# A change to a kernel

A Trainium2 kernel in raw Bass. Each change is traced through the code before it is run; then its result is given, and at the end why.

## The inputs

From the reference program:

~~~python
D_MODEL = 1024
BATCH = 1
SEQ = 1024
DEPTH = 1
DEC_BATCH = 1
DEC_SEQ = 64
PAST_LEN = 1024
CHUNK = 64
Q_BLOCK = 128
H_A = 8
DH_A = 64
H_B = 4
DH_B = 64
DV_B = 2 * DH_B
W_A = H_A * DH_A
W_B = H_B * DV_B
D_FF = 2816
CONV_W = 3
EPS = 1e-6
LAYER_IDX = 1
LAMBDA_INIT = 0.8 - 0.6 * math.exp(-0.3 * (LAYER_IDX - 1))
ALIBI_SLOPES = np.array([2.0 ** (-8.0 * (i + 1) / H_B) for i in range(H_B)], dtype=np.float32)
SPLIT_POINTS = [W_A, 2 * W_A, 3 * W_A, 3 * W_A + H_A,
                3 * W_A + H_A + W_B, 3 * W_A + H_A + 2 * W_B, 3 * W_A + H_A + 3 * W_B,
                3 * W_A + H_A + 3 * W_B + D_MODEL]
N_IN = 3 * W_A + H_A + 3 * W_B + 2 * D_MODEL
kernel_name = 'hybrid_fox_diff_convffn_stream_step'
_drawn_inputs = setup_inputs
def setup_inputs(seed: int = 0) -> dict:
    key = jax.random.key(seed)
    keys = jax.random.split(key, 28)
    def n(i, shape, scale):
        return scale * jax.random.normal(keys[i], shape, jnp.float32)
    return {
        'x_prompt': n(0, (BATCH, SEQ, D_MODEL), 1.0),
        'x_sample': n(1, (DEC_BATCH, DEC_SEQ, D_MODEL), 1.0),
        'cache_a_k': n(2, (DEC_BATCH, PAST_LEN, H_A, DH_A), 1.0),
        'cache_a_v': n(3, (DEC_BATCH, PAST_LEN, H_A, DH_A), 1.0),
        'cache_a_logf': jax.nn.log_sigmoid(2.0 + n(4, (DEC_BATCH, PAST_LEN, H_A), 1.0)),
        'cache_b_k': n(5, (DEC_BATCH, PAST_LEN, H_B, 2, DH_B), 1.0),
        'cache_b_v': n(6, (DEC_BATCH, PAST_LEN, H_B, DV_B), 1.0),
        'state_ffn_conv': n(7, (DEC_BATCH, CONV_W - 1, 2 * D_FF), 1.0),
        'g_attn': 1.0 + n(8, (D_MODEL,), 0.1),
        'w_in': n(9, (D_MODEL, N_IN), D_MODEL ** -0.5),
        'b_f': 2.0 + n(10, (H_A,), 0.5),
        'qn_a': 1.0 + n(11, (DH_A,), 0.1),
        'kn_a': 1.0 + n(12, (DH_A,), 0.1),
        'qn_b': 1.0 + n(13, (DH_B,), 0.1),
        'kn_b': 1.0 + n(14, (DH_B,), 0.1),
        'lambda_q1': n(15, (DH_B,), 0.1),
        'lambda_k1': n(16, (DH_B,), 0.1),
        'lambda_q2': n(17, (DH_B,), 0.1),
        'lambda_k2': n(18, (DH_B,), 0.1),
        'subln_b': 1.0 + n(19, (DV_B,), 0.1),
        'w_oa': n(20, (W_A, D_MODEL), W_A ** -0.5),
        'w_ob': n(21, (W_B, D_MODEL), W_B ** -0.5),
        'w_out': n(22, (D_MODEL, D_MODEL), D_MODEL ** -0.5),
        'g_ffn': 1.0 + n(23, (D_MODEL,), 0.1),
        'w_up': n(24, (D_MODEL, 2 * D_FF), D_MODEL ** -0.5),
        'conv_w': n(25, (CONV_W, 2 * D_FF), CONV_W ** -0.5),
        'conv_b': n(26, (2 * D_FF,), 0.01),
        'w_down': n(27, (D_FF, D_MODEL), D_FF ** -0.5),
    }
def setup_inputs(seed=0):
    import zlib
    import numpy as np
    out = dict(_drawn_inputs(seed))
    spreads = {}
    factors = {'cache_a_logf': 4.407, 'qn_a': 3.28, 'lambda_k2': 4.028, 'conv_b': 8.0}
    for name, (base, spread) in spreads.items():
        noise = np.random.default_rng([zlib.crc32(name.encode()), seed]).standard_normal(out[name].shape)
        drawn = base * np.exp(spread * noise) if base else spread * noise
        out[name] = __import__('jax').numpy.asarray(drawn.astype(out[name].dtype))
    for name, factor in factors.items():
        out[name] = (out[name] * factor).astype(out[name].dtype)
    return out
~~~

## The kernel

This version passes the check below. Parts that the changes do not touch are left out, as marked.

~~~python
import math
from contextlib import ExitStack
import concourse.bass as bass
from concourse import mybir
F32 = mybir.dt.float32
F32R = mybir.dt.float32r
F16 = mybir.dt.float16
BF16 = mybir.dt.bfloat16
I32 = mybir.dt.int32
ALU = mybir.AluOpType
ACT = mybir.ActivationFunctionType
AX = mybir.AxisListType.X
P = 128
D = 1024
T_P = 1024
T_S = 64
T = T_P + T_S
PAST = 1024
KB = D // P
# ... lines 20 to 32 left out
CHUNKS = [(0, 364), (364, 364), (728, 360)]
# ... lines 34 to 37 left out
UNITS = 8
# ... lines 39 to 41 left out
PROLOGUE_PLAN = ["F0", "Q0", "F1", "Q1", "F2", ("WP", 2), ("WS", 2), ("W", "K"), "Q2", ("CLOG",), ("FORGET",),
                 "K0", "K1", "K2", ("W", "V"), "SQ0", "SQ1", "SQ2", "SK0", "SK1", "SK2", "KC0", "KC1",
                 ("WA", 0), ("WA", 1), ("X", 0), "V0", ("X", 1), "V1", ("NORM",), ("X", 2), "V2", ("VA",), ("X", 3),
                 "VT0", "VT1", "VT2", "VS0", ("VB",), ("X", 4), ("X", 5), ("X", 6), ("X", 7), ("WP", 3), ("WS", 3), ("SCALE",),
                 ("SPLIT", 0, 1), "KT0", "KT1", "KT2", ("WFIRST",), ("SPLIT", 2)]
AHEAD = 4
# ... lines 48 to 56 stand in the diff
                 (1, 1): ["CS0", "SQ1"], (2, 0): ["V2"], (2, 1): ["SQ2"],
                 (3, 0): ["K0"], (3, 1): ["K1", "SK0"], (4, 0): ["K2", "SK1"],
                 (4, 1): ["SK2", "VT0"], (5, 0): ["VT1", "VT2"], (5, 1): ["G00"], (6, 0): ["VS0"],
                 (6, 1): ["G01"], (7, 0): ["G02"], (7, 1): ["KC0"],
# ... lines 61 to 73 stand in the diff
    acts, pending = [], []
    plan = [("GS",)]
    def jobs(slot):
        for n in slots.get(slot, []):
            if isinstance(n, tuple):
                plan.append(n)
                continue
# ... lines 81 to 144 left out
        if not nxt and n in MERGE_WEIGHTS_AT:
# ... lines 146 to 154 left out
    if nxt:
        plan.append(("H", "FIRST"))
        plan.append(("L", "FIRST"))
    jobs("end")
    if nxt:
        plan.append(("SPLIT", 2))
    assert not pending and not acts
# ... lines 162 to 168 stand in the diff
    job, item, exp, grp = {}, {}, {}, {}
    for it in plan:
        if it[0] == "J":
            job[it[1]] = len(job) + 1
        elif it[0] == "S":
            i, c = it[1:]
            for m in range(2):
                item[i, c, m] = len(item) + 1
        elif it[0] == "E":
            for m in range(2):
                exp[it[1], m] = len(exp) + 1
        elif it[0] == "T":
            grp[it[1:]] = len(grp) + 1
    assert len(item) == ITEMS and len(exp) == 2 * NT
    return job, item, exp, grp
# ... lines 184 to 188 left out
def build(nc, ins, outs):
# ... lines 190 to 202 left out
    gate_scr = nc.dram_tensor("gate_scr", (16, P, T), F32).ap()
# ... lines 204 to 252 left out
    banks = [pb(f"bank{i}", [P, 512]) for i in range(2)]
# ... lines 254 to 315 left out
    gate_st = [zv, sqq]
# ... lines 317 to 322 left out
    wsp3 = [[sb3(f"w3_{'hl'[h]}{s}", [P, KB, P], F32R) for h in range(2)] for s in range(2)]
# ... lines 324 to 326 left out
    ms = [sb3m(f"m_{'hl'[h]}", [P, KB, T], F32R) for h in range(2)]
# ... lines 328 to 369 left out
    S = {n: sem(n) for n in names}
    def wait(e, name, value):
        if isinstance(value, int) and value <= 0:
            return
        e.wait_ge(S[name], value)
    def hold(e, name, value, own):
        if isinstance(value, int) and value <= 0:
# ... lines 377 to 396 stand in the diff
            self.p0 = u * 18
            self.g0 = u * 18 if kind == "A" else u * 9 + 36
        def turn(self, i):
            return TILES.index(i) % 2
        def buffer(self, i, m):
            return (self.grp[i, m] - 1) % 2
# ... lines 403 to 405 left out
        def turned_after(self, i, m):
            g = self.grp[i, m]
            before = {n: t for t, n in self.grp.items()}.get(g - 1)
            return 2 if i <= 3 and before[0] <= 3 else 1
        def batch(self, late):
            return self.u * 2 + (4 + late)
# ... lines 412 to 419 stand in the diff
            body(Unit(u, "A" if u < 4 else "B", u < 7))
    block = ctx.enter_context(nc.Block())
    @block.sync
    def _(sp):
        def load_w(home, src):
            sp.dma_start(wraw[home], src).then_inc(S[f"wraw_s{home}"], 16)
        for name, c in (("F", Z_F), ("Q", Z_QA)):
            load_w(PROLOGUE_BLOCKS[name][2], w_in_v[:, :, c:c + P])
        x_rows = x_p.rearrange("o (t p) d -> (o p) t d", p=P)
        for g, (a, b) in enumerate(((0, 1), (1, 3), (3, 6), (6, 8))):
            sp.dma_start(x_tm[:, a:b, :], x_rows[:, a:b, :]).then_inc(S[f"ld_t{g}"], 16)
        sp.dma_start(x_tm[0:T_S, 8, :], x_s[0]).then_inc(S["ld_t3"], 16)
        for name, c in (("K", Z_KA), ("V", Z_VA)):
            load_w(PROLOGUE_BLOCKS[name][2], w_in_v[:, :, c:c + P])
        def spread_roots(count, n):
            sp.wait_ge(S["pj_d"], count)
            sp.dma_start(ms_scr[0:2], sqq[0:2, :]).then_inc(S["ms_o"], 16)
            sp.dma_start(ms_scr[2:4], sqk[0:2, :]).then_inc(S["ms_o"], 16)
            sp.wait_ge(S["ms_o"], n * 32 + 32)
            sp.dma_start(meansq[:], ms_scr.rearrange("r t -> (r t)").rearrange("(p c) -> p c", p=P)
                         ).then_inc(S["ms_i"], 16)
            sp.wait_ge(S["rt_d"], n + 1)
            sp.dma_start(rt_scr.rearrange("r t -> (r t)").rearrange("(p c) -> p c", p=P), root[:]
                         ).then_inc(S["rt_o"], 16)
            sp.wait_ge(S["rt_o"], n * 16 + 16)
# ... lines 445 to 448 left out
        sp.wait_ge(S["wl_d"], 2)
# ... lines 450 to 452 left out
        sp.wait_ge(S["wl_d"], 4)
# ... lines 454 to 463 left out
        def body(U):
# ... lines 465 to 467 left out
            sp.wait_ge(S["wl_d"], U.block("K") - 5)
            load_w(HOME["K"], after_next("K", U.u, U.next_kind == "B"))
            for g, name in enumerate(("G0", "G1")):
                sp.wait_ge(S["wl_d"], U.block(name) - 5)
                load_w(HOME[name], gv[U.u][g])
            spread_roots(U.j0 + U.job["SK2"], U.u + 1)
            fixed = isinstance(U.u, int)
            for g, name in enumerate(("Q", "V")):
                sp.wait_ge(S["wl_d"], U.block(name))
                load_w(HOME[name], gv[7][g] if fixed and U.u == 6 else
# ... lines 478 to 484 stand in the diff
        for s in range(2):
            sp.dma_start(wraw3[s][:, 0:4, :], oa[0][s]).then_inc(S[f"w3_s{s}"], 16)
            sp.dma_start(wraw3[s][:, 4:8, :], ob[0][s]).then_inc(S[f"w3_s{s}"], 16)
        with sp.Fori(1, 4) as i:
            for s in range(2):
                sp.wait_ge(S["w3l"], i * 2 + (s - 1))
                sp.dma_start(wraw3[s][:, 0:4, :], oa[i][s]).then_inc(S[f"w3_s{s}"], 16)
                sp.dma_start(wraw3[s][:, 4:8, :], ob[i][s]).then_inc(S[f"w3_s{s}"], 16)
        with sp.Fori(4, 8) as i:
            for s in range(2):
                sp.wait_ge(S["w3l"], i * 2 + (s - 1))
                sp.dma_start(wraw3[s][:], wo[i - 4][s]).then_inc(S[f"w3_s{s}"], 16)
# ... lines 497 to 499 left out
        for ng in GROUPS:
            with sp.Fori(0, ng) as i:
                for s in range(2):
                    sp.wait_ge(S["w3l"], i * 2 + (2 * base + s - 1))
                    sp.dma_start(wraw3[s][:], up[i + f0][s]).then_inc(S[f"w3_s{s}"], 16)
            base += ng
            with sp.Fori(0, 4) as i:
                for s in range(2):
                    sp.wait_ge(S["w3l"], i * 2 + (2 * base + s - 1))
                    sp.dma_start(wraw3[s][:, 0:ng, :], dn[i][s][:, f0:f0 + ng, :]).then_inc(S[f"w3_s{s}"], 16)
# ... lines 510 to 512 left out
    def _(pool):
# ... lines 514 to 529 left out
        for i in range(6):
            src = [conv_w[0], conv_w[1], conv_w[2], conv_b, st_conv[0, 0], st_conv[0, 1]][i]
            pool.dma_start(rows[:, i, :], src.rearrange("(b c) -> b c", c=P)).then_inc(S["ld_vec"], 16)
# ... lines 533 to 550 left out
        def load_kc(to, un):
            pool.dma_start(kc_tm[:], heads(c_ak if to == "A" else c_bk, 8)[un]).then_inc(S["ld_kc"], 16)
# ... lines 553 to 573 left out
        def body(U):
            u, loc = U.u, (U.u if U.kind == "A" else U.u - 4)
            if U.nxt:
                nk = U.next_kind
                un = (0 if nk != U.kind else loc + 1)
                hold(pool, "pj_f", U.j0, "hold_pool")
                load_kc(nk, un)
            hold(pool, "norm_d", u + 1, "hold_pool")
            pool.dma_start(vc_raw, heads(c_av if U.kind == "A" else c_bv, 8)[loc]).then_inc(S["ld_vc"], 16)
            if U.nxt:
                store_kv("v", nk, un, v_tm, U.j0 + U.job["VT2"])
                store_kv("k", nk, un, k_tm, U.j0 + U.job["KT2"])
# ... lines 586 to 607 stand in the diff
                pool.dma_start(gates[g][:], gate_scr[g * KB + fb]).then_inc(S["ld_g"], 16)
        pool.wait_ge(S["mg_f"], 3 * KB)
        pool.wait_ge(S["gmul"], 3 * KB)
        pool.wait_ge(S["m_l"], 3 * KB)
        pool.memset(ones4[:], 1.0 / D).then_inc(S["on4"], 1)
        for fb in range(KB):
# ... lines 614 to 630 left out
    def _(pe):
        def mm(out, w, x, first, last, **kw):
            return pe.matmul(out, w, x, start=first, stop=last, **kw)
        def split_product(out, ws, xs, kblocks, tok, lo=0, hi=None):
            steps = [(k, ab) for k in kblocks for ab in PASSES]
            for i in range(lo, len(steps) if hi is None else hi):
                k, (a, b) = steps[i]
                r = mm(out, ws[a][:, k, :], xs[b][:, k, tok], i == 0, i == len(steps) - 1)
            return r
# ... lines 640 to 643 left out
        def proj(bank, block_no, slot, c, lo, hi):
            if c == 0 and lo == 0:
                pe.wait_ge(S["wl_d"], block_no)
            c0, m = CHUNKS[c]
            return split_product(bank[:, 0:m], wsp[slot], xn, range(KB), slice(c0, c0 + m), lo, hi)
        def transposed(bank, src, tiles, tail_rows=T_S):
            for j, t in enumerate(tiles):
                n = T_S if t == 8 else P
                r = pe.transpose(bank[0:n, P * j:P * j + P], src[:, P * t:P * t + n], ident[:])
            return r
        def job(name, n, idx, base_of, U=None, lo=0, hi=None):
            bank = bank_of(idx, U)
            if lo == 0:
                wait(pe, "pj_d", n - 2)
                for x in range(2):
# ... lines 659 to 665 stand in the diff
                    no, slot, _ = PROLOGUE_BLOCKS[kind]
                else:
                    no, slot = U.block(kind), SLOT[kind]
                r = proj(bank, no, slot, c, lo, hi)
                if hi is not None:
                    return
            elif kind in ("SQ", "SK"):
                pe.wait_ge(S["pj_d"], base_of(f"{kind[1]}{c}"))
                if U is None and name == "SQ0":
                    pe.wait_ge(S["cst"], 5)
                c0, m = CHUNKS[c]
                sq = sqq if kind == "SQ" else sqk
                r = mm(bank[0:2, 0:m], half_ones[:, 0:P:DH], sq[:, c0:c0 + m], True, True)
            elif kind == "VT":
                pe.wait_ge(S["pj_d"], base_of("V2"))
                r = transposed(bank, zv, TGROUPS[c])
            elif kind in ("VS", "CS"):
                if kind == "VS":
                    pe.wait_ge(S["va_d"], 1 if U is None else U.u + 2)
# ... lines 685 to 687 left out
            elif kind == "KT":
                pe.wait_ge(S["norm_d"], 1 if U is None else U.u + 2)
                r = transposed(bank, zk, TGROUPS[c])
            elif kind == "KC":
                pe.wait_ge(S["ld_kc"], 16 if U is None else U.u * 16 + 32)
# ... lines 693 to 701 left out
            r.then_inc(S["pj_f"], 1)
        def normalised(t):
            pe.wait_ge(S["xh_d"], t + 1)
            wait(pe, "xl_s", t - 1)
# ... lines 706 to 771 left out
        def body(U):
# ... lines 773 to 775 left out
            for it in U.plan:
# ... lines 777 to 779 left out
                if it[0] in ("HALF", "J"):
                    idx = U.job[it[1]]
# ... lines 782 to 784 left out
                elif it[0] == "S":
# ... lines 786 to 796 left out
                    src, at, q0 = (ks, k0, P * i) if i < 8 else (kcs, k0, T - P) if k0 < PAST else (ks, T_P, T - P)
# ... lines 798 to 809 left out
                elif it[0] == "T":
                    i, m = it[1:]
                    g = U.g0 + U.grp[i, m]
                    if U.kind == "A":
                        pe.wait_ge(S["p_d"], U.p0 + U.exp[i, m])
                    else:
                        pe.wait_ge(S["cb_d"], U.grp[i, m] + (U.u * 9 - 36))
# ... lines 817 to 820 left out
                    src, out = sc[U.turn(i)][m], U.turned(i, m)
# ... lines 822 to 830 left out
                elif it[0] == "WP" and it[1]:
                    pe.wait_ge(S["tl_d"], U.g0 + len(U.grp))
# ... lines 833 to 837 left out
                elif it[0] == "AV":
# ... lines 839 to 854 left out
                    for tb, (src, kb, nk) in enumerate(parts):
                        last = tb == len(parts) - 1
# ... lines 857 to 861 left out
        def branch(s, x, tok, g, begin=False):
# ... lines 863 to 871 left out
        def merge(i):
            for s in range(2):
# ... lines 874 to 879 left out
                for c, (c0, m) in enumerate(CHUNKS):
# ... lines 881 to 884 left out
                    tok = slice(c0, c0 + m)
                    if not begin or c == 2:
                        branch(s, x, tok, 0)
                    branch(s, x, tok, 1, begin and c == 0).then_inc(S["mg_f"], 1)
        pe.wait_ge(S["o_d"], 108)
# ... lines 890 to 897 stand in the diff
                for part in range(2):
                    r = mm(sums_out[c], ones_r[:], sq4s[fb % 2][part][:, c0:c0 + n],
                           fb == 0 and part == 0, fb == KB - 1 and part == 1)
            r.then_inc(S["ms4_f"], 1)
        def spread_peaks(out, n, number):
            pe.wait_ge(S["fp_d"], number)
            mm(out, ones_b[:], peak_b[:, n:n + 1], True, True).then_inc(S["fp_f"], 1)
        for fb in range(KB):
            pe.wait_ge(S["w3l"], KB + fb + 1)
            for c, (c0, m) in enumerate(CHUNKS):
                j = 3 * fb + c
                if fb >= 6 and c == 2:
# ... lines 910 to 916 stand in the diff
        spread_peaks(psS[:, 2:3], 2, 3)
        blk, f0 = 2 * KB, 0
        for gi, ng in enumerate(GROUPS):
            pe.wait_ge(S["dn_free"], 24 * gi + 3)
            def up(i, h, more):
                pe.wait_ge(S["w3l"], i * 2 + (blk + h + 1))
                for c, (c0, m) in enumerate(CHUNKS):
# ... lines 924 to 994 left out
    def _(act):
# ... lines 996 to 1001 left out
        def w_high(slot, home, batch, sem_name=None, value=None):
            if sem_name:
                act.wait_ge(S[sem_name], value)
            act.wait_ge(S["ws_d"], batch * 4 - 1)
            copy(wsp[slot][0][:], wraw[home], scale=w_scale[:, home:home + 1]).then_inc(S["wh_d"], 1)
        def evacuate(name, n, idx, base_of, U=None):
            bank = bank_of(idx, U)
# ... lines 1009 to 1018 stand in the diff
                if c == 0:
                    act.wait_ge(S["ld_small"], 16 * 14)
                r = act.activation(fz[:, tok], bank[0:H_A, 0:m], ACT.Identity, bias=bf_t, scale=inverse[0:H_A, :])
            elif kind in ("Q", "K"):
                z, q = (zq, sqq) if kind == "Q" else (zk, sqk)
                if c == 0 and U is not None:
                    act.wait_ge(S["spl_d"], U.u * 3 + 3)
                    if kind == "Q":
                        wait(act, "st_g1", U.u * 16)
# ... lines 1028 to 1031 left out
            elif kind == "V":
                if c == 0 and U is not None:
                    wait(act, "st_g0", U.u * 16)
                r = copy(zv[:, tok], src, scale=inverse)
            elif kind in ("SQ", "SK"):
                c0, m = CHUNKS[c]
# ... lines 1038 to 1054 left out
            elif kind in ("VS", "CS"):
                if U is not None:
                    act.wait_ge(S["vb_d" if kind == "CS" else "cb2_d"], U.u + 1)
                r = copy(peaks[:], bank[:, 0:P])
            elif kind == "KC":
                if U is not None:
                    act.wait_ge(S["s_f"], U.s0 + U.item[8, 2, 1])
# ... lines 1062 to 1072 stand in the diff
                    act.wait_ge(S[f"st_g{g}"], U.u * 16)
                if c == 0 and U.nxt:
                    act.wait_ge(S["norm_d"] if g == 1 else S["va_d"], U.u + 2)
                if c == 0 and g == 0 and not U.nxt:
                    act.wait_ge(S["gh2_d"], 1)
                if not U.nxt:
                    inverse = last_inv[:, g:g + 1]
# ... lines 1080 to 1090 left out
            r.then_inc(S["pj_d"], 1)
        def norm_roots(U=None):
            act.wait_ge(S["ms_i"], 16 if U is None else U.u * 16 + 32)
            act.activation(root[:], meansq[:], ACT.Sqrt, bias=eps_t).then_inc(S["sq_rt"], 1)
        def split_qkv(U=None, parts=(0, 1, 2)):
            if U is None:
                if 0 in parts:
                    act.wait_ge(S["norm_d"], 1)
                    act.wait_ge(S["xT_f"], KB)
                else:
                    act.wait_ge(S["pj_d"], J1["VT2"])
                    act.wait_ge(S["vpad"], 2)
            else:
                if 0 in parts:
                    act.wait_ge(S["norm_d"], U.u + 2)
                    act.wait_ge(S["s_f"], U.s0 + ITEMS)
                else:
                    act.wait_ge(S["av_f"], U.g0 + (18 if U.kind == "A" else 9))
                    act.wait_ge(S["pj_d"], U.j0 + U.job["VT2"])
            for part in parts:
                if part == 2:
                    act.wait_ge(S["vb_d"], 1 if U is None else U.u + 2)
                    copy(v_hl[:, 0:8, 0, :], v_tm[:, 0:8, :], scale=v_scale).then_inc(S["sph_d"], 1)
# ... lines 1114 to 1116 left out
        def square(t):
# ... lines 1118 to 1120 left out
            wait(act, "sq_d", t - 1)
# ... lines 1122 to 1128 left out
        def x_high(t):
            n = T_S if t == 8 else P
            src = (psS if t % 2 else psT)[:, 0:KB * n].rearrange("p (k c) -> p k c", c=n)
            act.wait_ge(S["ms_f"], t + 1)
            copy(xn[0][:, :, P * t:P * t + n], src).then_inc(S["xh_s"], 1)
# ... lines 1134 to 1164 left out
        for it in PROLOGUE_PLAN:
# ... lines 1166 to 1179 left out
            elif it[0] == "FORGET":
                act.wait_ge(S["lam_v"], 3)
                act.activation(lamt[:, 130:132], lamt[:, 128:130], ACT.Exp).then_inc(S["lam_a"], 1)
                act.wait_ge(S["pj_d"], J1["F2"])
                act.activation(fa[:], fz[:], ACT.Abs).then_inc(S["fz_e"], 1)
                act.wait_ge(S["fz_e"], 1)
                act.activation(fa[:], fa[:], ACT.Exp, scale=-1.0).then_inc(S["fz_e"], 1)
# ... lines 1187 to 1197 left out
        def body(U):
            u = U.u
            for it in U.plan:
                if it[0] == "J":
                    idx = U.job[it[1]]
                    evacuate(it[1], U.j0 + idx, idx, lambda name: U.j0 + U.job[name], U)
                elif it[0] == "VC":
                    act.wait_ge(S["ld_vc"], u * 16 + 16)
                    wait(act, "av_f", U.g0)
                    act.wait_ge(S["cb2_d"], u + 1)
                    copy(vc_hl[:, :, 0, :], vc_raw, scale=c_scale)
                    copy(v_hl[:, 8, 0, :], v_tm[:, 8, :], scale=c_scale).then_inc(S["vch_d"], 1)
                elif it[0] == "E":
                    i, = it[1:]
                    c, n, x = len(KEY_CHUNKS[i]) - 1, keys_of(i), U.turn(i)
                    for m in range(2):
                        low = 6 * x + 3 * m + c
                        act.wait_ge(S["s_d"], U.s0 + U.item[i, c, m])
# ... lines 1216 to 1226 left out
                elif it[0] == "SQO":
# ... lines 1228 to 1231 left out
                        act.wait_ge(S["iv_d"], u + 1)
                    else:
                        act.wait_ge(S["om_d"], g - 1 + (u * 9 - 36))
                    act.activation(junk[:], o_tm[:, i, :], ACT.Square, scale=c_inv if i == 8 else o_inv,
                                   accum_out=sumsq[:, i:i + 1]).then_inc(S["om_d"], 1)
# ... lines 1237 to 1243 stand in the diff
                elif it[0] == "SPLIT":
                    split_qkv(U, it[1:])
                    if 2 in it[1:] and U.kind == "A" and U.next_kind == "B":
                        act.wait_ge(S["dst"], 1)
                        act.activation(dist, dist_i, ACT.Abs).then_inc(S["dst_a"], 1)
                elif it[0] == "OFIN" and U.kind == "B":
                    act.wait_ge(S["ssq_d"], u - 3)
                    act.activation(rsub, sumsq, ACT.Sqrt, bias=eps_t, scale=1.0 / P).then_inc(S["rs_d"], 1)
# ... lines 1252 to 1256 left out
                elif it[0] == "OS":
                    if it[1] == 0:
                        act.wait_ge(S["s_f"], U.s0 + ITEMS)
                        act.wait_ge(S["av_f"], U.g0 + U.grp[8, 0])
                    out_high(it[1])
        def w3_high(s, loaded, sem_name, value):
            act.wait_ge(S[f"w3_s{s}"], loaded)
            wait(act, sem_name, value)
            copy(wsp3[s][0][:], wraw3[s][:]).then_inc(S["w3h"], 1)
# ... lines 1266 to 1278 stand in the diff
            for s in range(2):
                for c, (c0, m) in enumerate(CHUNKS):
                    j, x = i * 6 + (3 * s + c), (3 * s + c) % 2
                    act.wait_ge(S["mg_d"], j + 1)
                    if isinstance(i, int) and j == 0:
                        act.wait_ge(S["ol_d"], UNITS)
                    copy(ms[0][:, i * 2 + s, c0:c0 + m], mt[x][0][:, 0:m], scale=0.5).then_inc(S["m_h"], 1)
# ... lines 1286 to 1292 left out
        copy(ones_r[:], ones4[:]).then_inc(S["ones_d"], 1)
        def square4(fb):
            act.wait_ge(S["x1_d"], 3 * fb + 3)
            wait(act, "ms4_f", fb - 1)
# ... lines 1297 to 1299 left out
        def up_high(s):
            copy(w_f[s][0], wraw3[s][:], scale=f_scale[:, s:s + 1]).then_inc(S["w3h"], 1)
        for fb in range(KB):
# ... lines 1303 to 1306 left out
            else:
                act.wait_ge(S["wo_f"], 3 * fb + 3)
# ... lines 1309 to 1312 left out
        for k in range(KB):
            copy(x2s[0][:, k, :], x1[:, k, :], scale=x_gain[:, k:k + 1]).then_inc(S["x2h"], 1)
# ... lines 1315 to 1317 left out
        for c, (c0, n) in enumerate(CHUNKS):
            act.activation(rstd4[:, c0:c0 + n], sums_out[c], ACT.Sqrt, bias=eps_t).then_inc(S["sqrt4"], 1)
# ... lines 1320 to 1323 left out
        for gi, ng in enumerate(GROUPS):
            if gi:
                act.wait_ge(S["dn_f"], 24 * gi)
            def pair_of(i, more):
                for h in range(2):
# ... lines 1329 to 1343 left out
                    else:
                        copy(wsp3[h][0][:], wraw3[h][:]).then_inc(S["w3h"], 1)
# ... lines 1346 to 1361 left out
            def down(i):
                for s in range(2):
                    if not (final and isinstance(i, int) and i == 3):
# ... lines 1365 to 1369 left out
                        else:
                            copy(wsp3[s][0][:], wraw3[s][:]).then_inc(S["w3h"], 1)
                    if final:
                        wait(act, f"y_o{s}", i * 32)
# ... lines 1374 to 1393 left out
    def _(dve):
# ... lines 1395 to 1407 left out
        def w_low(slot, home, number):
            dve.wait_ge(S["wh_d"], number)
            scaled_rest(wsp[slot][1][:], wraw[home], w_scale[:, home:home + 1], wsp[slot][0][:]).then_inc(S["wl_d"], 1)
        def w_peak(home, loaded):
            dve.wait_ge(S[f"wraw_s{home}"], loaded * 16)
# ... lines 1413 to 1441 left out
        def x_scaled(t):
            n = T_S if t == 8 else P
            wait(dve, "ms_f", t - 2)
            dve.scalar_tensor_tensor(xs_t[t % 3][0:n], x_tm[0:n, t, :], x_rs[0:n, t:t + 1], gain_b[0:n],
                                     ALU.mult, ALU.mult).then_inc(S["xh_d"], 1)
        def x_low(t):
            n = T_S if t == 8 else P
            src = (psS if t % 2 else psT)[:, 0:KB * n].rearrange("p (k c) -> p k c", c=n)
            high, low = (h[:, :, P * t:P * t + n] for h in xn)
            dve.wait_ge(S["xh_s"], t + 1)
            scaled_rest(low, src, 1.0, high).then_inc(S["xl_s"], 1)
# ... lines 1453 to 1486 left out
        def invert_roots(U=None):
            dve.wait_ge(S["sq_rt"], 1 if U is None else U.u + 2)
            dve.reciprocal(root[:], root[:]).then_inc(S["rt_d"], 1)
        def normalize(U=None):
            kind = "A" if U is None else U.next_kind
            dve.wait_ge(S["rt_i"], 64 if U is None else U.u * 64 + 128)
            for z, q, g in ((zq, sqq, gq_a if kind == "A" else gq_b), (zk, sqk, gk_a if kind == "A" else gk_b)):
                r = dve.scalar_tensor_tensor(z[:], z[:], g, q[:], ALU.mult, ALU.mult)
            r.then_inc(S["norm_d"], 1)
        def split_qkv(U=None, parts=(0, 1, 2)):
# ... lines 1497 to 1504 left out
        def scale_of(found, scale, inverse, n0, p_inverse):
# ... lines 1506 to 1514 left out
            return dve.tensor_scalar(inverse, inverse, p_inverse, None, ALU.mult).then_inc(S[found], 1)
        def peak_of_v(U=None):
            dve.wait_ge(S["pj_d"], J1["V2"] if U is None else U.j0 + U.job["V2"])
            dve.tensor_reduce(out=v_peak, in_=zv[:, 0:T_P], axis=AX, op=ALU.max,
                              apply_absolute_value=True).then_inc(S["va_d"], 1)
        def scale_v(U=None):
            dve.wait_ge(S["pj_d"], J1["VS0"] if U is None else U.j0 + U.job["VS0"])
            to_b = U is not None and U.next_kind == "B"
            scale_of("vb_d", v_scale, v_inv, 0 if U is None else U.u * 8 + 8, p_inv_b if to_b else 1.0 / P_SCALE)
        def cached_k_low(n, bank, c):
            dve.wait_ge(S["pj_d"], n)
# ... lines 1526 to 1583 left out
        def body(U):
# ... lines 1585 to 1587 left out
            for it in U.plan:
                if it[0] == "J" and it[1][:2] == "KC":
                    idx = U.job[it[1]]
                    cached_k_low(U.j0 + idx, bank_of(idx, U), int(it[1][2]))
                elif it[0] == "GS":
                    dve.wait_ge(S["pj_d"], U.j0)
# ... lines 1594 to 1611 left out
                elif it[0] == "CB":
                    dve.wait_ge(S["pj_d"], U.j0 + U.job["CS0"])
# ... lines 1614 to 1627 left out
                elif it[0] == "S":
# ... lines 1629 to 1631 left out
                    for m in range(2):
# ... lines 1633 to 1640 left out
                        if c:
                            dve.wait_ge(S["s_d"], U.s0 + U.item[i, c - 1, m])
# ... lines 1643 to 1648 left out
                elif it[0] == "C":
                    i, n = it[1], keys_of(it[1])
                    c = U.grp[i, 0]
                    dve.wait_ge(S["p_d"], U.p0 + U.exp[i, 1])
# ... lines 1653 to 1673 left out
                elif it[0] == "AV":
# ... lines 1675 to 1677 left out
                    if U.grp[i, m] == 1 and (not isinstance(u, int) or u > 0):
                        dve.wait_ge(S["pj_f"], U.j0)
# ... lines 1680 to 1727 left out
        def w3_low(s, number):
            dve.wait_ge(S["w3h"], number)
            rest(wsp3[s][1][:], wraw3[s][:], wsp3[s][0][:]).then_inc(S["w3l"], 1)
# ... lines 1731 to 1779 left out
        for fb in range(KB):
# ... lines 1781 to 1831 left out
        for gi, ng in enumerate(GROUPS):
            def pair_of(i, more, later):
                dve.wait_ge(S["fi_d"], i + (f0 + 1))
                for h in range(2):
                    dve.wait_ge(S["u_free"], i * 2 + (2 * f0 + h + 1))
                    inv = f_inv[:, h:h + 1]
                    for c, (c0, m) in enumerate(CHUNKS):
                        x = 3 * h + c
                        dve.wait_ge(S["up_f"], i * 6 + (6 * f0 + x + 1))
                        src = ring_u[x]
# ... lines 1842 to 1955 left out
~~~

## The check

Each version is built for the chip and then run in the instruction-level simulator with its race detector on. The run must end, and the outputs must be finite and agree with the reference within bounds. A version can fail by a data race, a semaphore race, a deadlock, NaN or inf, wrong values, a read of memory that it has not written, or a refusal by the build. The simulator fills memory that was never written with NaN and refuses most reads of bytes that still belong to an earlier tile.

## Change 1, to the kernel above

~~~diff
--- before.py
+++ after.py
@@ -48,9 +48,9 @@
 PROLOGUE_JOBS = [x for x in PROLOGUE_PLAN if isinstance(x, str)]
 PROLOGUE_BLOCKS = {"F": (1, 1, 1), "Q": (2, 0, 0), "K": (3, 1, 2), "V": (4, 0, 3), "FIRST": (5, 0, 0)}
 BATCHES = {"late": (0, 2), "early": (2, 5)}
-MERGE_WEIGHTS_AT = (6, 7)
+MERGE_WEIGHTS_AT = (5, 6)
 LOW_AT = [3, 4, 5, 6, 7, 2, 1, 0]
-def unit_plan(kind, nxt, short=False):
+def unit_plan(kind, nxt):
     if nxt:
         slots = {"first": [("WA", 2), "Q0"], "second": [("WA", 3), ("WA", 4), "Q1", ("WP", 0)],
                  "third": [("WS", 0), "Q2"], (0, 0): ["V0"], (0, 1): ["SQ0"], (1, 0): ["V1"],
@@ -61,13 +61,12 @@
                  (8, 0): ["G10", "KC1", "KT0", "KT1", "KT2", ("WA", 0), ("WA", 1)],
                  (8, 1): ["G11", ("WP", 1), ("WS", 1)],
                  "end": ["G12", "OT0", "OT1", "OT2"]}
-        if short:
-            slots.update({(6, 1): [], (7, 0): ["G01"], (8, 0): ["KC1", "KT0", "KT1", "KT2", ("WA", 0), ("WA", 1)], (8, 1): ["G02", ("WP", 1), ("WS", 1)], "end": ["OT0", "OT1", "OT2"]})
     else:
-        slots = {"first": ["G20"], "second": ["G21"], "third": ["G22"], (0, 0): ["G00"], (1, 0): ["G01"], (1, 1): ["CS0"], (2, 0): ["G02"], (3, 0): ["G10"], (4, 0): ["G11", "G12"], "end": ["OT0", "OT1", "OT2"]}
+        slots = {"first": ["G00"], "second": ["G01"], "third": ["G02"], (0, 0): ["G10"], (1, 0): ["G11"], (1, 1): ["CS0"],
+                 (2, 0): ["G12"], "end": ["OT0", "OT1", "OT2"]}
     at_once = {"CS0": [("CB",)]}
     then = {"CS0": [("VC",)], **({"VT2": [("ROOT",)]} if nxt else {})}
-    later = {"VS0": [("VB",)], "CS0": [("VCL",)], **({"V2": [("VA",)], "VT2": [("RD",)], "G01" if short else "G02": [("SCALE",)]} if nxt else {})}
+    later = {"VS0": [("VB",)], "CS0": [("VCL",)], **({"V2": [("VA",)], "VT2": [("RD",)], "G02": [("SCALE",)]} if nxt else {})}
     for a, b in WEIGHTS_AFTER[nxt].items():
         then[a] = then.get(a, []) + [("H", b)]
         later[a] = later.get(a, []) + [("L", b)]
@@ -162,7 +161,7 @@
     return plan
 WEIGHTS_AFTER = {True: {"Q0": "V", "V1": "K", "K2": "G0", "G01": "G1"}, False: {"G00": "G1"}}
 BLOCKS = {True: ["Q", "V", "K", "G0", "G1"], False: ["G0", "G1"]}
-SLOT = {"FIRST": 0, "Q": 0, "V": 1, "K": 0, "G0": 0, "G1": 1, "G2": 1}
+SLOT = {"FIRST": 0, "Q": 0, "V": 1, "K": 0, "G0": 0, "G1": 1}
 HOME = {"FIRST": 0, "Q": 0, "V": 1, "K": 2, "G0": 3, "G1": 4}
 LAST_HOME = {"G0": 0, "G1": 1}
 def plan_index(plan):
@@ -377,20 +376,21 @@
             return
         e.wait_ge(S[name], value)
         e.sem_inc(S[own], 1)
-    PLANS = [unit_plan("A" if u < 4 else "B", u < 7, u == 6) for u in range(UNITS)]
-    INDEX = [plan_index(p) for p in PLANS]
+    PLANS = {(k, n): unit_plan(k, n) for k, n in (("A", True), ("B", True), ("B", False))}
+    INDEX = {kn: plan_index(p) for kn, p in PLANS.items()}
     JOBS1 = PROLOGUE_JOBS
-    J_START = [len(JOBS1) + sum(len(INDEX[v][0]) for v in range(u)) for u in range(UNITS)]
+    J_PRO, J_UNIT = len(JOBS1), len(INDEX["A", True][0])
+    assert J_UNIT % 2 == 0 and J_UNIT == len(INDEX["B", True][0])
     J1 = {n: i + 1 for i, n in enumerate(JOBS1)}
     def bank_of(idx, U):
-        return banks[(idx - 1 + (0 if U is None else U.j0)) % 2]
+        return banks[(idx - 1 + (0 if U is None else J_PRO)) % 2]
     class Unit:
         def __init__(self, u, kind, nxt):
             self.u, self.kind, self.nxt = u, kind, nxt
-            self.plan = PLANS[u]
-            self.job, self.item, self.exp, self.grp = INDEX[u]
+            self.plan = PLANS[kind, nxt]
+            self.job, self.item, self.exp, self.grp = INDEX[kind, nxt]
             self.next_kind = None if not nxt else ("B" if kind == "B" or (isinstance(u, int) and u == 3) else "A")
-            self.j0 = J_START[u]
+            self.j0 = u * J_UNIT + J_PRO
             self.w0 = u * 5 + 4
             self.home = HOME if nxt else LAST_HOME
             self.s0 = u * ITEMS
@@ -412,8 +412,6 @@
         def scaled(self, name):
             return self.batch(1 if name == "FIRST" else 0 if self.nxt and name != "V" else -1)
         def block(self, name):
-            if name == "G2":
-                return self.w0
             return self.w0 + (6 if name == "FIRST" else BLOCKS[self.nxt].index(name) + 1)
     def units(e, body):
         for u in range(UNITS):
@@ -478,7 +476,7 @@
                        after_next(name, U.u + 1, U.kind == "B" or fixed and U.u >= 2))
         for u in range(UNITS - 1):
             body(Unit(u, "A" if u < 4 else "B", True))
-        wait(sp, "pj_f", J_START[7] + INDEX[7][0]["G12"])
+        wait(sp, "pj_f", J_PRO + 7 * J_UNIT + INDEX["B", False][0]["G12"])
         oa = w_oa.rearrange("(k p) (i s c) -> i s p k c", p=P, c=P, s=2)
         ob = w_ob.rearrange("(k p) (i s c) -> i s p k c", p=P, c=P, s=2)
         wo = w_out.rearrange("(k p) (i s c) -> i s p k c", p=P, c=P, s=2)
@@ -586,22 +584,20 @@
                 if nk == "A":
                     hold(pool, "s_d", U.s0 + ITEMS, "hold_pool")
                     load_cum(un)
-            for g, of, job in ((1, 6, "G22"), (0, u, "G02"), (1, u, "G12")):
-                if job not in U.job:
-                    continue
-                hold(pool, "pj_d", U.j0 + U.job[job], "hold_pool")
-                pool.dma_start(gate_scr.rearrange("(u g) p t -> u g p t", g=2)[of][g], gate_st[g][:]
+            for g in range(2):
+                hold(pool, "pj_d", U.j0 + U.job[f"G{g}2"], "hold_pool")
+                pool.dma_start(gate_scr.rearrange("(u g) p t -> u g p t", g=2)[u][g], gate_st[g][:]
                                ).then_inc(S[f"st_g{g}"], 16)
                 if g == 0 and U.kind == "A" and U.next_kind == "B":
                     pool.wait_ge(S["s_d"], U.s0 + ITEMS)
                     pool.iota(dist_i, pattern=[[-1, T]], base=T - P, channel_multiplier=1).then_inc(S["dst"], 1)
         units(pool, body)
-        pool.wait_ge(S["pj_f"], J_START[7] + INDEX[7][0]["G12"])
+        pool.wait_ge(S["pj_f"], J_PRO + 7 * J_UNIT + INDEX["B", False][0]["G12"])
         pool.wait_ge(S["av_f"], 72 + 36)
         pool.wait_ge(S["st_g0"], 16 * 8)
         pool.wait_ge(S["st_g1"], 16 * 8)
         pool.wait_ge(S["om_d"], 36)
-        pool.wait_ge(S["pj_d"], J_START[7] + INDEX[7][0]["OT2"])
+        pool.wait_ge(S["pj_d"], J_PRO + 7 * J_UNIT + INDEX["B", False][0]["OT2"])
         for fb in range(KB):
             wait(pool, "gmul", 3 * fb)
             for g in range(2):
@@ -659,7 +655,7 @@
                     if idx - 2 == (J1 if U is None else U.job).get(f"KC{x}"):
                         pe.wait_ge(S["kcl_d"], (0 if U is None else U.u * 2 + 2) + x + 1)
             kind, c = name[:-1], int(name[-1])
-            if kind in ("F", "Q", "K", "V", "G0", "G1", "G2"):
+            if kind in ("F", "Q", "K", "V", "G0", "G1"):
                 if U is None and kind in ("F", "Q") and lo == 0:
                     pe.wait_ge(S["xl_s"], 3 * c + 3)
                 if U is None:
@@ -890,8 +886,7 @@
         merge(0)
         with pe.Fori(1, 4) as i:
             merge(i)
-        pe.wait_ge(S["m_l"], 3 * KB)
-        pe.wait_ge(S["ones_d"], 1)
+        pe.wait_ge(S["m_l"], 3 * KB - 3)
         def sums4(fb):
             pe.wait_ge(S["sq4l"], fb + 1)
             for c, (c0, n) in enumerate(CHUNKS):
@@ -910,7 +905,13 @@
                     pe.wait_ge(S["onb"], 1)
                     spread_peaks(psS[:, fb - 6:fb - 5], fb - 6, fb - 5)
                 wait(pe, "x1_d", j - 1)
-                split_product(banks[j % 2][:, 0:m], wsp3[fb % 2], ms, range(KB), slice(c0, c0 + m)).then_inc(S["wo_f"], 1)
+                if fb == 0:
+                    split_product(banks[j % 2][:, 0:m], wsp3[0], ms, range(KB), slice(c0, c0 + m), 0, 3 * KB - 3)
+                    pe.wait_ge(S["m_l"], 3 * KB - 2 + c)
+                split_product(banks[j % 2][:, 0:m], wsp3[fb % 2], ms, range(KB), slice(c0, c0 + m),
+                              3 * KB - 3 if fb == 0 else 0).then_inc(S["wo_f"], 1)
+            if fb == 1:
+                pe.wait_ge(S["ones_d"], 1)
             if fb >= 1:
                 sums4(fb - 1)
         pe.wait_ge(S["x1_d"], 3 * KB)
@@ -1009,10 +1010,10 @@
             kind, c = name[:-1], int(name[-1])
             u = 0 if U is None else U.u + 1
             act.wait_ge(S["pj_f"], n)
-            if kind in ("F", "Q", "K", "V", "G0", "G1", "G2"):
-                home = PROLOGUE_BLOCKS[kind][2] if U is None else HOME["G1"] if kind == "G2" else U.home[kind]
+            if kind in ("F", "Q", "K", "V", "G0", "G1"):
+                home = PROLOGUE_BLOCKS[kind][2] if U is None else U.home[kind]
                 inverse = w_inv[:, home:home + 1]
-            if kind in ("F", "Q", "K", "V", "G0", "G1", "G2"):
+            if kind in ("F", "Q", "K", "V", "G0", "G1"):
                 c0, m = CHUNKS[c]
                 src, tok = bank[:, 0:m], slice(c0, c0 + m)
             if kind == "F":
@@ -1062,11 +1063,6 @@
                 elif c == 0:
                     act.wait_ge(S["csum_d"], 2)
                 r = copy(kcs[0][:, 512 * c:512 * c + 512], bank[:])
-            elif kind == "G2":
-                if c == 0:
-                    act.wait_ge(S["st_g1"], U.u * 16 - 16)
-                    act.wait_ge(S["norm_d"], U.u + 1)
-                r = act.activation(gate_st[1][:, tok], src, ACT.Tanh, scale=inverse)
             elif kind in ("G0", "G1"):
                 g = int(kind[1])
                 if c == 0 and not U.nxt:
@@ -1237,7 +1233,7 @@
                 elif it[0] == "H":
                     name = it[1]
                     before = {"V": U.j0, "K": U.j0 + U.job.get("Q2", 0), "G0": U.j0 + U.job.get("K2", 0),
-                              "G1": U.j0 + U.job["V2" if U.nxt else "G22"], "FIRST": U.j0 + U.job["G02"]}[name]
+                              "G1": U.j0 + U.job.get("V2", 0), "FIRST": U.j0 + U.job["G02"]}[name]
                     w_high(SLOT[name], HOME[name] if U.nxt else LAST_HOME[name], U.scaled(name), "pj_f", before)
                 elif it[0] == "ROOT":
                     norm_roots(U)
@@ -1266,13 +1262,13 @@
         def out_high(k):
             copy(os_[0][:, k, :], o_raw[k]).then_inc(S["oh_d"], 1)
         units(act, body)
-        last = J_START[7]
+        last = J_PRO + 7 * J_UNIT
         act.wait_ge(S["st_v"], 256)
         act.wait_ge(S["st_k"], 256)
         act.wait_ge(S["av_f"], 108)
         act.wait_ge(S["o_d"], 108)
         act.wait_ge(S["of_d"], UNITS)
-        act.wait_ge(S["pj_d"], last + INDEX[7][0]["OT2"])
+        act.wait_ge(S["pj_d"], last + INDEX["B", False][0]["OT2"])
         for k in range(4, UNITS):
             out_high(k)
         def merge(i):
~~~

### Trace

1. Hunks in diff order.
 - `MERGE_WEIGHTS_AT` goes from (6, 7) to (5, 6); `short` leaves `unit_plan`.
 - The `short` slots go. Unit 6 gets the full slot table back. Unit 7's slots become G00..G02 in first/second/third, then G10, G11, G12 at (0,0), (1,0), (2,0).
 - `later` attaches SCALE to G02 always.
 - `SLOT`, `block`, `job`, `evacuate`, the H table and the pool loop lose G2.
 - `PLANS`/`INDEX` are keyed by (kind, nxt). `J_START` becomes `J_PRO + u * J_UNIT`, and `bank_of` uses `J_PRO`.
 - Waits on G12 and OT2 are rewritten in sp, pool and act.
 - The pool stores both gates per unit (`gate_st`, `st_g0`, `st_g1`, `gate_scr`).
 - PE: the `m_l` wait drops from 24 to 21, block fb=0 is split into two partial products, and `ones_d` is awaited at fb=1 (`banks`, `ms`, `ones_r`).

2. Job numbering. Do the job counts satisfy the new assert? A unit with `nxt` holds Q 3, V 3, SQ 3, CS 1, K 3, SK 3, VT 3, G0 3, VS 1, KC 2, G1 3, KT 3, OT 3, which is 34. That is even, and A and B share the table. The prologue strings are F 3, Q 3, K 3, V 3, SQ 3, SK 3, KC 2, VT 3, VS 1, KT 3, which is 27. So `J_PRO` = 27, unit 0 has j0 = 27, unit 3 has 129, unit 7 has 265.

3. Bank parity. `bank_of` adds 27 where `U.j0` was added; j0 is now 27 + 34u, and 34u is even. Unit 7's first job is global number 266 and uses banks[(1 - 1 + 27) % 2] = banks[1]; unit 6's last has idx 34 and uses banks[(33 + 27) % 2] = banks[0]. They alternate, so `wait(pe, "pj_d", n - 2)` still covers the previous reader. KC banks: idx - 2 equal to KC0 is KC1 if G10 lies between, and the `kcl_d` wait remains. Closed.

4. Are old names left over? `J_START`, `INDEX[7]` and `PLANS[u]` are replaced at every printed use. `U.job["G02"]` and `U.job[f"G{g}2"]` exist in all three plans. `"G1": U.j0 + U.job.get("V2", 0)` gives V2 for `nxt` and j0 for unit 7. The left-out plan lines are unchanged text and are said to be untouched.

5. Unit 7 weights. w0 = 39, so G0 is block 40 and G1 block 41. Unit 6 has w0 = 34, so its FIRST is 34 + 6 = 40: the same load into slot 0. Does G1 in slot 1 overwrite weights still read? The H step waits `pj_f` ≥ j0 = 265, that is, all of unit 6's jobs including G12, the last slot-1 product. The skill page on TensorE says matmuls complete in program order, so the count covers them. Raw weights: sp loads `gv[7][1]` into home 1 after `wl_d` ≥ unit 6's V block, 36; `U.scaled` is batch 6*2 + 5 = 17, the WS 1 of unit 6 that remains at (8,1). Closed.

6. Unit 6 with G1 restored. H G1 follows G01 and waits `pj_f` ≥ V2; block is 34 + 5 = 39. Evacuation waits `norm_d` ≥ 8, which unit 6's normalisation gives (prologue 1 + units 0 to 6). FIRST waits G02, the last slot-0 product. This is the form of units 4 and 5 in the same table.

7. Gate staging. `gate_st[0]` is zv and `gate_st[1]` is sqq. Unit 7 G00 waits `st_g0` ≥ 112 and G10 waits `st_g1` ≥ 112. Units 0 to 6 each store once per gate: 7 * 16 = 112. Formerly unit 6's second gate reached 112 through G22; now through the ordinary loop. The destination is `[u][g]`, rows 2u + g, 16 rows in all. The pool's final waits need 128 = 8 * 16 each, and unit 7 stores both. Closed.

8. Can the pool's queue deadlock? In unit 6 it holds on G02, then on G12, both in unit 6's plan. In unit 7 it holds `norm_d` ≥ 8, loads vc, then holds G02 and G12. None needs a later pool instruction. G00 of unit 7 waits `gh2_d`, whose increment is not printed; GS opens the plan and waits `pj_d` ≥ 265, reached before G00. The lines that fill `last_inv` are left out.

9. Merge weights. sp starts `wraw3` after `pj_f` reaches G12 of unit 7, the last projection there in both versions. G12 was at (4,0) with weights at n = 6, 7; it is now at (2,0) with weights at n = 5, 6. The gap grows from two to three, so no new cycle shows. Any alias of `wraw3` is in left-out lines; w_low for G1 and all projections have finished when the wait passes.

10. The split wo block. `PASSES` gives 3 steps per k (3*KB is the total used for the end), so steps 0..20 cover k = 0..6 and 21..23 cover k = 7. `m_l` counts block i*2 + s, three chunks each: 21 means blocks 0..6 of `ms` are complete. Then c = 0, 1, 2 wait 22, 23, 24, which are j = 21, 22, 23, exactly block 7 chunk c. The first call ends with i = 20, so stop is false; the second begins at i = 21, start false, ending at 23 with stop true. For fb > 0, lo = 0. The single increment per chunk keeps `wo_f` at 3 per fb. `split_product` with hi = 21 returns r, unused.

11. Does the group stay whole? Banks[0] is filled by 21 matmuls, then PE waits, then 3 more add. Nothing else on PE intervenes, and the start clears only that bank per the skill page on PSUM. Chunk 1 uses the other bank. Chunk 2 (j = 2) waits `x1_d` ≥ 1 before reusing banks[0].

12. Could wo start while the merge's PSUM outputs are unread? At `m_l` = 21, products j = 22, 23 may still await the readers. If the merge accumulated in `banks`, this would be a conflict. The tensors used in `branch` are left out. Its g = 0 part for two chunks is started early (`if not begin or c == 2`), with A outputs prepared by OS in unit 7's plan, while OT jobs alternate over `banks`; this points to other PSUM for g = 0. For g = 1 nothing printed decides. It stays a residual risk.

13. Does anything else lean on the old 24? Pool still waits `m_l` ≥ 24 before the `ones4` memset. ACT writes `ones_r`, then raises `ones_d`; PE awaits it at fb = 1 before `sums4(0)`, the first reader of `ones_r`. `sums_out` is written there, after `sq4l` ≥ 1, which needs `x1_d` ≥ 3, hence `wo_f` ≥ 3 and `m_l` = 24. `spread_peaks` into psS comes at fb = 6, later still.

14. Deadlock around the new waits? Of PE, `m_l` 22..24 need only `mg_f` increments that it issued before this loop; the rest is other engines' work. `ones_d` needs `m_l` = 24, already awaited in fb = 0 chunk 2. ACT's later `square4(0)` waits `x1_d`, which follows fb = 0 and does not need PE past it. Closed.

15. Weighing. Numbering, weights, gate stores and chunk counts all come out exact. The riskiest new access is the write to banks[0] at `m_l` = 21; its data reads are closed by `pe.wait_ge(S["m_l"], 3 * KB - 3)`, and those of k = 7 by `pe.wait_ge(S["m_l"], 3 * KB - 2 + c)`, while its bank is closed only by inference. The forecast is a pass, and a data race on PSUM is the first alternative.

Verdict before the run: it passes the check (chance of passing: 76 in 100).

### Result

The version passed the check.

## Why change 1 passed

A near version deadlocked:

~~~text
DeadlockException: Deadlock detected!
simulate(): machine quiescent with 42 timeline(s) still parked — deadlock:
  core 0 I-12975: parked on SemWait { wait: SyncWait { sync_type: semaphore, id: 221, ant_name: Some("vb_d"), wait_mode: sem_ge_imm, wait_value: Some(8), wait_reg: None }, receive_overhead_ns: 8 }
  core 0 I-16075: parked on SemWait { wait: SyncWait { sync_type: semaphore, id: 165, ant_name: Some("sph_d"), wait_mode: sem_ge_imm, wait_value: Some(24), wait_reg: None }, receive_overhead_ns: 7 }
[cut]
~~~

From that version to this one (the hunks that bear on the fault; 14 others are left out):

~~~diff
--- before.py
+++ after.py
@@ -62,11 +62,10 @@
                  (8, 1): ["G11", ("WP", 1), ("WS", 1)],
                  "end": ["G12", "OT0", "OT1", "OT2"]}
-        if short:
-            slots.update({(5, 1): [], (6, 1): [], (7, 0): ["G00"], (8, 0): ["G01", "KC1", "KT0", "KT1", "KT2", ("WA", 0), ("WA", 1)], (8, 1): [("WP", 1), ("WS", 1)], "end": ["G02", "OT0", "OT1", "OT2"]})
     else:
-        slots = {"first": ["G20"], "second": ["G21"], "third": ["G22"], (0, 0): ["G00"], (1, 0): ["G01"], (1, 1): ["CS0"], (2, 0): ["G02"], (3, 0): ["G10"], (4, 0): ["G11", "G12"], "end": ["OT0", "OT1", "OT2"]}
+        slots = {"first": ["G00"], "second": ["G01"], "third": ["G02"], (0, 0): ["G10"], (1, 0): ["G11"], (1, 1): ["CS0"],
+                 (2, 0): ["G12"], "end": ["OT0", "OT1", "OT2"]}
     at_once = {"CS0": [("CB",)]}
     then = {"CS0": [("VC",)], **({"VT2": [("ROOT",)]} if nxt else {})}
-    later = {"VS0": [("VB",)], "CS0": [("VCL",)], **({"V2": [("VA",)], "VT2": [("RD",)], "VS0" if short else "G02": [("SCALE",)]} if nxt else {})}
+    later = {"VS0": [("VB",)], "CS0": [("VCL",)], **({"V2": [("VA",)], "VT2": [("RD",)], "G02": [("SCALE",)]} if nxt else {})}
     for a, b in WEIGHTS_AFTER[nxt].items():
         then[a] = then.get(a, []) + [("H", b)]
@@ -378,18 +377,19 @@
         e.wait_ge(S[name], value)
         e.sem_inc(S[own], 1)
-    PLANS = [unit_plan("A" if u < 4 else "B", u < 7, u == 6) for u in range(UNITS)]
-    INDEX = [plan_index(p) for p in PLANS]
+    PLANS = {(k, n): unit_plan(k, n) for k, n in (("A", True), ("B", True), ("B", False))}
+    INDEX = {kn: plan_index(p) for kn, p in PLANS.items()}
     JOBS1 = PROLOGUE_JOBS
-    J_START = [len(JOBS1) + sum(len(INDEX[v][0]) for v in range(u)) for u in range(UNITS)]
+    J_PRO, J_UNIT = len(JOBS1), len(INDEX["A", True][0])
+    assert J_UNIT % 2 == 0 and J_UNIT == len(INDEX["B", True][0])
     J1 = {n: i + 1 for i, n in enumerate(JOBS1)}
     def bank_of(idx, U):
-        return banks[(idx - 1 + (0 if U is None else U.j0)) % 2]
+        return banks[(idx - 1 + (0 if U is None else J_PRO)) % 2]
     class Unit:
         def __init__(self, u, kind, nxt):
             self.u, self.kind, self.nxt = u, kind, nxt
-            self.plan = PLANS[u]
-            self.job, self.item, self.exp, self.grp = INDEX[u]
+            self.plan = PLANS[kind, nxt]
+            self.job, self.item, self.exp, self.grp = INDEX[kind, nxt]
             self.next_kind = None if not nxt else ("B" if kind == "B" or (isinstance(u, int) and u == 3) else "A")
-            self.j0 = J_START[u]
+            self.j0 = u * J_UNIT + J_PRO
             self.w0 = u * 5 + 4
             self.home = HOME if nxt else LAST_HOME
~~~

Easiest place to break: the job that SCALE is hung on when unit 6 returns to the common plan. Here `"G02": [("SCALE",)]` uses a key of its own, so `"VS0": [("VB",)]` survives in `later` in every `nxt` plan.

The near version, whose `PLANS` passed `u == 6` as `short`, wrote `"VS0" if short else "G02": [("SCALE",)]` inside the unpacked dict. A Python dict literal keeps the last value of a repeated key, so unit 6 lost its VB. VB is the item that stands for `scale_v`, whose `scale_of("vb_d", ...)` names the semaphore.

The count fits the message. The prologue and units 0 to 5 give `vb_d` 1 + 6 = 7. ACT's `split_qkv` part 2 waits `U.u + 2` = 8 in unit 6, which is `vb_d` with `wait_value: Some(8)`. Its copy, which raises `sph_d`, comes after that wait, so `sph_d` stays short and the wait for 24 (likely DVE's, in left-out lines) parks too; 24 fits one increment for each of three parts in the prologue and units 0 to 6, though the lines for parts 0 and 1 are left out.

The deciding rule, that each waited count must be reached by increments actually present in the plan, comes from the code and the message. The kernel before change 1 used `"G01" if short`, also a distinct key.

The split product holds through `pe.wait_ge(S["m_l"], 3 * KB - 3)` for k = 0..6 and, for k = 7, through `pe.wait_ge(S["m_l"], 3 * KB - 2 + c)`, which reaches 22, 23, 24.

On a chip. No chip run of this version is shown, and a pass in the simulator leaves that open.

The trace in hindsight. Steps 2, 3, 7 and 10 decided it: 34 and 27 jobs, matching bank parity, 7 * 16 = 112 gate-store counts, and `m_l` 21 then 22 to 24, all recounted. Step 1 noted that SCALE is attached to G02 but no later step tested the keys of `later` against each other, which is where the near version failed. Step 12 rested on left-out `branch` lines and a guess about PSUM; the pass settles that doubt for the simulator only. Step 8 left `gh2_d` and `last_inv` open, and step 9 the aliases of `wraw3`; the run ended with right values, so both are settled there as well.

To carry over. When a plan table is built from dict literals with unpacked parts, check that a moved item does not reuse a key already present, and count each semaphore's increments in every unit's plan against its waits.
